# A change to a kernel

A Trainium2 kernel in raw Bass. Each change is traced through the code before it is run; then its result is given, and at the end why.

## The inputs

From the reference program:

~~~python
D_MODEL = 1024
BATCH = 1
SEQ = 512
DEPTH = 2
DEC_BATCH = 1
DEC_SEQ = 32
PAST_LEN = 1024
CHUNK = 64
N_EVEN = (DEPTH + 1) // 2
N_ODD = DEPTH // 2
D_A = D_MODEL // 2
D_B = D_MODEL // 2
CONV_A_WIDTH = 31
POOL_WINDOWS = (2, 4, 8, 16)
N_POOL_GROUPS = len(POOL_WINDOWS)
D_POOL_GROUP = D_B // N_POOL_GROUPS
POOL_BUF = max(POOL_WINDOWS) - 1
D_IN_EVEN = 2 * D_A + D_B
D_C = D_MODEL
CONV_C_WIDTH = 3
PEER_HEADS = 8
PEER_NKEYS = 128
PEER_EXPERTS = PEER_NKEYS * PEER_NKEYS
PEER_TOPK = 16
PEER_DQ = 256
PEER_DHALF = PEER_DQ // 2
PEER_BLOCK = 128
N_MOD = 6
EPS = 1e-6
kernel_name = 'hybrid_conv_pool_peer_stream_step'
~~~

The reference program's inputs, by name, type and shape:

~~~text
x_prompt: float32 [1, 512, 1024]
x_sample: float32 [1, 32, 1024]
state_conv_a: float32 [1, 1, 30, 512]
state_pool_b: float32 [1, 1, 15, 512]
state_conv_c: float32 [1, 1, 2, 1024]
c_prompt: float32 [1, 1024]
c_sample: float32 [1, 1024]
norm_mix_g: float32 [2, 1024]
norm_ffn_g: float32 [2, 1024]
w_ada: float32 [2, 1024, 6144]
b_ada: float32 [2, 6144]
w_in_even: float32 [1, 1024, 1536]
dw_a: float32 [1, 31, 512]
db_a: float32 [1, 512]
ln_a_g: float32 [1, 512]
ln_a_b: float32 [1, 512]
w_pool: float32 [1, 4, 128, 128]
pool_scale: float32 [1, 512]
w_out_even: float32 [1, 1024, 1024]
w_in_odd: float32 [1, 1024, 3072]
dw_c: float32 [1, 3, 1024]
w_out_odd: float32 [1, 1024, 1024]
peer_wq: float32 [2, 1024, 2048]
peer_k1: float32 [2, 8, 128, 128]
peer_k2: float32 [2, 8, 128, 128]
peer_u: float32 [2, 16384, 1024]
peer_v: float32 [2, 16384, 1024]
final_g: float32 [1024]
~~~

## The kernel

This version passes the check below. Parts that the changes do not touch are left out, as marked.

~~~python
from contextlib import ExitStack, contextmanager
import numpy as np
import concourse.bass as bass
from concourse import mybir
ALU = mybir.AluOpType
ACT = mybir.ActivationFunctionType
AX = mybir.AxisListType
F32 = mybir.dt.float32
F16 = mybir.dt.float16
U32 = mybir.dt.uint32
P = 128
D = 1024
KD = D // P
LAYERS = 2
NP_, NS_ = 512, 32
T = NP_ + NS_
HALF = T // 2
DA = 512
KA = DA // P
WA, WC = 31, 3
WINDOWS = (2, 4, 8, 16)
PB = max(WINDOWS) - 1
HEADS, NKEYS, TOPK = 8, 128, 16
# ... lines 24 to 28 left out
PAIRS = 4
U_SCALE, W_SCALE = 32.0, 16.0
# ... lines 31 to 35 left out
QBUF = 4
SAMPLE = 4
ROUTE = (SAMPLE, 0, 1, 2, 3)
SPAN = {SAMPLE: 4, 0: 7, 1: 7, 2: 6, 3: 6}
TILE_BATCHES = {t: (NS_ if t == SAMPLE else P) // BATCH for t in ROUTE}
NBATCH = sum(TILE_BATCHES.values())
ADA_SLOTS, IN_SLOTS, OUT_SLOTS, Q_SLOTS = 12, (3, 6), 2, 4
BEFORE = ((5, 4), (5 + GROUPS + 6, 4 + GROUPS + 6))
EARLY = 4
# ... lines 45 to 50 stand in the diff
FREE_FROM, LAST_FREE = 9, 14
CORNER = max(WINDOWS)
ODD_ORDER = (2, 3, 4, 5, 0, 1)
EA_PAD, EB_PAD, EC_PAD = WA - 1, PB, WC - 1
EA_W, EB_W, EC_W = T + 2 * EA_PAD, T + 2 * EB_PAD, T + 2 * EC_PAD
VECTORS = [("norm_mix_g", LAYERS * KD), ("norm_ffn_g", LAYERS * KD), ("b_ada", LAYERS * 6 * KD), ("db_a", KA),
           ("ln_a_g", KA), ("ln_a_b", KA), ("pool_scale", KA), ("final_g", KD), ("dw_a", KA * WA),
           ("dw_c", KD * WC), ("c", KD * 2)]
# ... lines 59 to 66 left out
    def at(self, ahead=0):
# ... lines 68 to 87 left out
class Walk:
    def __init__(self):
        self.use, self.act, self.dve = Count(), Count(), Count()
    def take(self, reader, n=1):
        self.use.n += n
        (self.act if reader == "act" else self.dve).n += n
        return self.use.n - 1
# ... lines 95 to 98 left out
def gate_steps(tile, i, j):
    if tile == SAMPLE:
        return range(j, j + 1) if i == SPAN[tile] - 1 else range(0)
    first = i - (SPAN[tile] - 2)
# ... lines 103 to 142 left out
def place(u):
    return u % (PAIRS - 1) if u < FIRST_USES else u % PAIRS
def ada_group(s):
    return (s % 2, s // 2, 2) if s < EARLY else (s // 4 + 1, s % 4, 4)
def rows_by(turn):
    return 2 * (turn + 1) if turn < 2 else 4 * turn
def ada_buffer(s):
    if s < EARLY:
        return FIRST_SLOTS.index(s), None
    i = s - EARLY
    if i in (2, 3):
        return 2 + i, None
    if i < FREE_FROM:
        return (0, 1, 4, 5)[i % 4], s - 4
    if i < LAST_FREE:
        return (0, 6, 4, 5)[i % 4], s - 4 if i > FREE_FROM else None
# ... lines 159 to 165 stand in the diff
    for l in range(LAYERS):
        if l == 0:
            use += FIRST_USES + 2
            act += POOL_AT - 1
        else:
            use += 4 * IN_SLOTS[l]
            act += KD
        done = use + 4 - act
        use += 4 * OUT_SLOTS + 1
        residual.append((done, use - act))
# ... lines 176 to 185 left out
def build(nc, xT, vectors, state_a, state_b, state_c, w_pool, keys, whole_w, split_w, U, V,
          out_y, out_ap, out_as, out_bp, out_bs, out_cp, out_cs, gates_dram, act_dram, x_dram):
    with ExitStack() as ctx:
        def sb(name, shape, dt=F32):
            return ctx.enter_context(nc.sbuf_tensor(name, shape, dt))
        def sem(name):
            return ctx.enter_context(nc.semaphore(name))
        X = sb("X", [P, KD, T])
        H = sb("H", [P, KD, T])
        ACCF = sb("ACC", [P, KD * T])
        ACC = ACCF[:, :].rearrange("p (k t) -> p k t", k=KD)
        Z16 = ACCF[:, :].bitcast(F16).rearrange("p (s k t) -> p s k t", s=2, k=KD)
        ring = sb("ring", [P, RING, SLOT])
        keyT = sb("keyT", [P, NQ, NKEYS])
        vec = sb("vec", [P, VEC_N])
        wpool = sb("wpool", [P, KA, P])
        ones = sb("ones", [P, P])
        ident = sb("ident", [P, P])
        iota = sb("iota", [P, TOPK])
        pairs = sb("pairs", [P, P, 2], F16)
        mod = sb("mod", [P, LAYERS, 6 * KD, 2])
        scale = sb("scale", [P, LAYERS, 2, KD, 2])
# ... lines 208 to 213 stand in the diff
            v = arena[:, at:at + n]
            if dt is not F32:
                v = v.bitcast(dt)
            names = "abcd"[:len(shape)]
            if len(shape) > 1:
                sizes = {k: s for k, s in zip(names, shape)}
                v = v.rearrange(f"p ({' '.join(names)}) -> p {' '.join(names)}", **sizes)
            return v
        def vecs(name):
            at, n = VEC_AT[name]
            return vec[:, at:at + n]
        early = keyT[:, :, :].rearrange("p c n -> p (c n)")
        mod_rows = early[:, 0:1024].rearrange("p (b n) -> p b n", b=2)
        cact = early[:, 1024:1328].rearrange("p (k m) -> p k m", k=KD)
        pick_row = early[:, 1328:1336]
        inv_count = early[:, 1336:1400].rearrange("p (g t) -> p g t", g=KA)
        corner = early[:, 1400:1464].rearrange("p (g t) -> p g t", g=KA)
        EA = part(0, KA, EA_W)
        EB = part(2416, KA, EB_W)
        CONV = part(4712, KA, EB_W)
        YC = part(7008, KA, T)
        SQ = part(9184, KA, T)
        SG = part(11360, 2, T)
# ... lines 237 to 242 stand in the diff
        S = part(0, 4, NQ, NKEYS)
        S5 = part(8192, 4, NKEYS)
        QT = part(8704, QBUF, T)
        ZT = part(8704 + QBUF * T, 4, NKEYS)
        QS = part(8704 + QBUF * T + 4 * NKEYS, NQ, NS_)
        V16 = arena[:, 14848:15872].rearrange("p (t h j k) -> p t h j k", t=4, h=HEADS, j=2)
        V5 = part(15872, 2, 2, TOPK)
        I16 = arena[:, 15936:16960].bitcast(U32).rearrange("p (t h j k) -> p t h j k", t=4, h=HEADS, j=2)
        I5 = part(16960, 2, 2, TOPK, dt=U32)
        CAND = part(0, HEADS, TOPK * TOPK)
        ZAP = part(2048, HEADS, TOPK * TOPK)
        PICK = part(4096, P, TOPK)
        PLACE = part(6144, 2, P, dt=U32)
        PLF = part(6400, 2, P)
# ... lines 257 to 260 left out
        GT = part(17280, P)
# ... lines 262 to 266 left out
        GG = small[:, 400:528].rearrange("p (h k) -> p h k", h=HEADS)
# ... lines 268 to 275 left out
        WT = part(13056, 2 * 4 * T).bitcast(F16).rearrange("p (g s j t) -> p g s j t", g=2, s=2, j=4)
        raw = [ring[:, i, :] for i in range(2)]
        parts = [ring[:, 2 + i, :].bitcast(F16).rearrange("p (s n) -> p s n", s=2) for i in range(2)]
        PS = ctx.enter_context(nc.psum_tensor("PS", [P, PAIRS, 1024], F32))
        vec_in, x_in, state_in, pool_in, keys_in = (sem(x) for x in "vec_in x_in state_in pool_in keys_in".split())
        mm_done = sem("mm_done")
        act_read = sem("act_read")
        dve_read = sem("dve_read")
        consts_made, pads_made, c_in = sem("consts_made"), sem("pads_made"), sem("c_in")
        ada_in = [sem(f"ada_in{i}") for i in range(7)]
        early_high, early_split = sem("early_high"), sem("early_split")
        rows_done, rows_read, turn_done, turn_read = (sem(x) for x in "rows_done rows_read turn_done turn_read".split())
        pooled, z_made, z_high = sem("pooled"), sem("z_made"), sem("z_high")
        c_sigmoid, cact_ready, mod_ready = sem("c_sigmoid"), sem("cact_ready"), sem("mod_ready")
        x_ready, sq_ready, std_ready, xn_ready, h_ready = (sem(x) for x in "x_ready sq_ready std_ready xn_ready h_ready".split())
        glu_ready, conv_ready, centered, ln_sig, z_ready = (
            sem(x) for x in "glu_ready conv_ready centered ln_sig z_ready".split())
        shifted, exped, gates_ready = sem("shifted"), sem("exped"), sem("gates_ready")
        hot_ready, keys_found = sem("hot_ready"), sem("keys_found")
        g_written = [sem(f"g_written{i}") for i in range(2)]
        raw_in = [sem(f"raw_in{i}") for i in range(2)]
        high_made = [sem(f"high_made{i}") for i in range(2)]
        split = [sem(f"split{i}") for i in range(2)]
        act_stored = [sem(f"act_stored{i}") for i in range(2)]
        act_in = [sem(f"act_in{i}") for i in range(2)]
        x_stored, x_back = sem("x_stored"), sem("x_back")
        hm_high, hm_split = sem("hm_high"), sem("hm_split")
# ... lines 303 to 308 stand in the diff
        mod_at = {"sh1": 0, "sc1": 1, "g1": 2, "sh2": 3, "sc2": 4, "g2": 5}
        CONSTS = 5
        COLS = (slice(0, HALF), slice(HALF, T))
        HALF_SEG = (((0, HALF, 0),), ((HALF, NP_, 0), (NP_, T, 1)))
        PIECES = tuple((h, a, b, s) for h in range(2) for a, b, s in HALF_SEG[h])
        PASSES = ((0, 0), (0, 1), (1, 0))
        def ps(u, n=T):
            return PS[:, place(u), 0:n]
# ... lines 317 to 322 left out
        def _(sp):
# ... lines 324 to 338 left out
            for l in range(LAYERS):
# ... lines 340 to 378 left out
                for h in range(2):
                    sp.wait_ge(dve_read, RESIDUAL[l][h])
# ... lines 381 to 423 left out
                sp.wait_ge(mm_done, U_USE[l] + U_USES)
# ... lines 425 to 453 left out
        def _(pe):
            w, wts, lanes = Walk(), Count(2), (Count(), Count())
            last = [None] * PAIRS
            ada_arrived = [0] * 7
            def begin(reader):
                pair = place(w.use.n)
                if last[pair] is not None:
                    who, value = last[pair]
                    pe.wait_ge(act_read if who == "act" else dve_read, value)
                u = w.take(reader)
                last[pair] = (reader, (w.act if reader == "act" else w.dve).at())
                return u
# ... lines 466 to 473 left out
            def project(u, i, h, ks, start, stop, ready=None):
                for k in ks:
                    if ready is not None:
                        ready(k)
                    for c in range(2):
                        at = k * 512 + (2 * i + c) % 4 * P
                        for n, (pw, ph) in enumerate(PASSES):
                            mm = pe.matmul(ps_halves(u)[:, c, :], parts[i // 2][:, pw, at:at + P], Z16[:, ph, k, COLS[h]],
                                           start=(start and n == 0 and k == ks[0]), stop=(stop and n == 2 and k == ks[-1]))
                return mm
            def chunk_part(u, l, lane, c, ks, ready=None):
                m = c % 4
                for k in ks:
                    if ready is not None:
                        ready(k)
                    for n, (pw, ph) in enumerate(PASSES):
                        for half in range(2):
                            mm = pe.matmul(ps_halves(u)[:, half, :], parts[lane][:, pw, k * 512 + m * P:k * 512 + (m + 1) * P],
                                           HM[l][:, ph, k, COLS[half]], start=(k == n == 0), stop=(k == KD - 1 and n == 2))
                return mm
            def project_chunk(l, lane, c):
                u = begin("act" if l == 0 or KD <= c < 2 * KD else "dve")
                chunk_part(u, l, lane, c, range(KD)).then_inc(mm_done, 1)
# ... lines 497 to 499 left out
            def column_sums(u, src, ks, chunks, semaphore, value, gap=0):
                for k in ks:
                    pe.wait_ge(semaphore, value + k)
                    for a, b, s in SEG:
                        mm = pe.matmul(ps(u)[:, a:b], ones[:, :], src[:, k, a + s * gap:b + s * gap],
                                       start=(k == 0), stop=(k == chunks - 1))
                return mm
            def half_sums(norm, h, u):
                chunks = KD if norm % 2 else 2
                for k in range(chunks):
                    if norm % 2 == 0:
                        pe.wait_ge(squares_added, norm + h + 1)
                    elif k % 2 == 0:
                        pe.wait_ge(half_sq, 4 * (2 * norm + h) + k // 2 + 1)
                    mm = pe.matmul(ps_halves(u)[:, 0, :], ones[:, :], H[:, k, COLS[h]], start=(k == 0), stop=(k == chunks - 1))
                mm.then_inc(mm_done, 1)
            def second_half(l):
                for i in range(4):
                    project(begin("dve"), i, 1, range(KD), True, True).then_inc(mm_done, 1)
                    if i == 0:
                        half_sums(2 * l, 0, begin("dve"))
            def ada_rows(s):
                b, r, n = ada_group(s)
                i, _ = ada_buffer(s)
                ada_arrived[i] += 1
                if r == 0 and b:
                    pe.wait_ge(rows_read, b)
                pe.wait_ge(ada_in[i], 16 * ada_arrived[i])
                for k in range(KD):
                    at = k % 4 * 32
                    mm = pe.matmul(PS[at:at + 32, PAIRS - 1, 0:512], cact[:, k, 6 - 2 * r:38 - 2 * r],
                                   ada_at[i][:, k * 512:(k + 1) * 512], start=(r == 0 and k < 4), stop=(r == n - 1 and k >= 4))
                mm.then_inc(rows_done, 1)
            def ada_turn(b):
                if b:
                    pe.wait_ge(turn_read, b)
                pe.wait_ge(rows_read, b + 1)
                for m in range(4):
# ... lines 538 to 549 stand in the diff
                    if i == 0:
                        pe.wait_ge(h_split, (2 * norm + h) * KD + k + 1)
                    for c in range(2):
                        at = k * 512 + (2 * i + c) * P
                        for n, (pw, ph) in enumerate(PASSES):
                            mm = pe.matmul(ps_halves(u)[:, c, :], parts[0][:, pw, at:at + P], of(ph, k),
                                           start=(k == n == 0), stop=(k == KD - 1 and n == 2))
                mm.then_inc(mm_done, 1)
            def first_slot(norm, of):
                split_ready(0)
                for i, h in ((0, 0), (1, 0), (0, 1), (1, 1)):
                    first_pair(norm, i, h, lambda ph, k: of(h, ph, k))
                    if (i, h) == (0, 0):
                        half_sums(norm, 1, begin("dve"))
            def queries(l):
# ... lines 565 to 568 left out
                for c in range(4, NQ):
# ... lines 570 to 572 left out
                    u = begin("act")
                    for k in range(KD):
                        for n, (pw, ph) in enumerate(PASSES):
                            for half in range(2):
                                mm = pe.matmul(ps_halves(u)[:, half, :], parts[lane][:, pw, k * 512 + c % 4 * P:k * 512 + (c % 4 + 1) * P],
                                               H16[:, k, half, ph, :], start=(k == n == 0), stop=(k == KD - 1 and n == 2))
                    mm.then_inc(mm_done, 1)
# ... lines 580 to 583 left out
            def scores(l, c):
                u = begin("act")
                pe.wait_ge(act_read, Q_ACT[l] + QUERY_AT[c] + 1)
                for t in range(4):
                    mm = pe.matmul(PS[:, place(u), t * P:(t + 1) * P], QT[:, c % QBUF, t * P:(t + 1) * P], keyT[:, c, :],
                                   start=True, stop=True)
                mm.then_inc(mm_done, 1)
            def sample_scores(l):
                u = begin("act")
                pe.wait_ge(act_read, Q_ACT[l] + QUERY_AT[NQ - 1] + 1)
                for x in range(4):
                    for g in range(4):
                        c, at = 4 * g + x, g * NS_
                        mm = pe.matmul(PS[at:at + NS_, place(u), x * NKEYS:(x + 1) * NKEYS], QS[:, c, :], keyT[:, c, :],
                                       start=True, stop=True)
                mm.then_inc(mm_done, 1)
            def u_block(lane, j):
                u = begin("act")
                for k in range(KD):
                    for n, (pu, ph) in enumerate(PASSES):
                        for half in range(2):
                            mm = pe.matmul(ps_halves(u)[:, half, :], parts[lane][:, pu, k * 512 + j * P:k * 512 + (j + 1) * P],
                                           H16[:, k, half, ph, :],
                                           start=(k == n == 0), stop=(k == KD - 1 and n == 2))
                mm.then_inc(mm_done, 1)
            def turn_picks(n, sample):
# ... lines 610 to 612 left out
                if sample:
                    for g in range(4):
# ... lines 615 to 618 left out
                        mm = pe.matmul(PS[at:at + NS_, place(u), 2 * P:2 * P + NS_], GG[:, 0:2, :].rearrange("p h k -> p (h k)"),
                                       ident[:, at:at + NS_], start=True, stop=True)
                else:
                    for j in range(2):
                        pe.transpose(ps(u)[:, j * P:(j + 1) * P], KEYS[:, j, :], ident[:, :])
                    mm = pe.transpose(ps(u)[:, 2 * P:3 * P], GG.rearrange("p h k -> p (h k)"), ident[:, :])
                mm.then_inc(mm_done, 1)
            def gate_step(buf, half):
                u = begin("act")
                for i in range(SUB):
                    b, e = 4 * half + i // 2, i % 2
                    for n in range(2):
                        mm = pe.matmul(ps(u, 1024)[:, i * P:(i + 1) * P], E2[:, buf, b, :, e], G1[:, buf, n, b, :, e],
                                       start=(n == 0), stop=(n == 1))
                mm.then_inc(mm_done, 1)
            def v_group(lane, grp):
                pe.wait_ge(split[lane], lanes[lane].at(1))
                for c in range(KD):
                    u = begin("dve")
                    for j in range(4):
                        if c == 0:
                            pe.wait_ge(w_ready, wts.at(j + 1))
                        for n, (pv, pw) in enumerate(PASSES):
                            for half in range(2):
                                mm = pe.matmul(ps_halves(u)[:, half, :], parts[lane][:, pv, j * D + c * P:j * D + (c + 1) * P],
                                               WT[:, grp, pw, j, half * HALF:(half + 1) * HALF],
                                               start=(j == n == 0), stop=(j == 3 and n == 2))
                    mm.then_inc(mm_done, 1)
                wts.n += 4
                lanes[lane].n += 1
            def last_v_group(l):
                split_ready(1)
                def pair(u, i, h):
                    for j in range(4):
                        if i == h == 0:
                            pe.wait_ge(w_ready, wts.at(j + 1))
                        for c in range(2):
                            at = j * D + (2 * i + c) * P
                            for n, (pv, pw) in enumerate(PASSES):
                                mm = pe.matmul(ps_halves(u)[:, c, :], parts[1][:, pv, at:at + P], WT[:, 1, pw, j, COLS[h]],
                                               start=(j == n == 0), stop=(j == 3 and n == 2))
                    mm.then_inc(mm_done, 1)
# ... lines 661 to 670 left out
            for l in range(LAYERS):
                if l == 0:
                    pe.wait_ge(consts_made, 1)
                    for _ in range(WARM):
                        pe.matmul(PS[:, PAIRS - 1, 0:P], ones[:, :], ones[:, :], start=True, stop=True)
                    pe.wait_ge(consts_made, CONSTS)
                    pe.wait_ge(cact_ready, 3)
                    column_sums(begin("dve"), H, range(KD), KD, sq_ready, 1).then_inc(mm_done, 1)
                    for s in FIRST_SLOTS[0:2]:
                        ada_rows(s)
                    ada_turn(0)
                    ada_rows(FIRST_SLOTS[2])
                    lead = [begin("act") for _ in LEAD[0:3]]
                    pe.wait_ge(early_split, 1)
                    chunk_part(lead[0], 0, 0, LEAD[0], range(KD // 2), lambda k: pe.wait_ge(hm_split, k + 1))
                    ada_rows(FIRST_SLOTS[3])
# ... lines 687 to 690 left out
                    for u, c in zip(lead, LEAD):
                        chunk_part(u, 0, 0, c, range(KD // 2, KD), lambda k: pe.wait_ge(hm_split, k + 1)).then_inc(mm_done, 1)
                    split_ready(1)
                    for c in LEAD[3:]:
                        project_chunk(0, 1, c)
                    for n, c in enumerate(BETWEEN):
                        ada_rows(EARLY + 2 * n)
                        ada_rows(EARLY + 2 * n + 1)
                        if c == 8:
                            split_ready(0)
# ... lines 701 to 725 stand in the diff
                    u2 = begin("dve")
                    project(u2, 2, 0, range(KA, KD), True, False)
                    u3 = begin("dve")
                    project(u3, 3, 0, range(KA, KD), True, False)
                    for i, u in enumerate((u0, u1, u2, u3)):
                        project(u, i, 0, range(KA), False, True, lambda k: pe.wait_ge(z_ready, k + 1)).then_inc(mm_done, 1)
                else:
                    first_slot(1, lambda h, ph, k: HM[1][:, ph, k, COLS[h]])
                    for i, slot in enumerate(ODD_ORDER):
# ... lines 735 to 738 left out
                    for i in range(4):
                        if i % 2 == 0:
                            split_ready(i // 2)
                        project(begin("dve"), i, 0, range(KD), True, True,
                                lambda k: pe.wait_ge(z_ready, KA + k + 1)).then_inc(mm_done, 1)
# ... lines 744 to 775 left out
        def _(act):
            w, lanes = Walk(), (Count(), Count())
            def next_use():
                act.wait_ge(mm_done, w.use.at(1))
                return w.take("act")
# ... lines 781 to 784 left out
            def root():
                w.take("dve")
                act.wait_ge(dve_read, w.dve.at())
# ... lines 788 to 790 left out
            def half_roots(norm, h):
                w.take("dve")
                act.wait_ge(dve_read, w.dve.at())
                act.activation(stat[:, 2, COLS[h]], stat[:, 0, COLS[h]], ACT.Abs_reciprocal_sqrt).then_inc(half_root, 1)
            def modulate_half(norm, h):
# ... lines 796 to 798 left out
                for k in range(KD):
                    act.wait_ge(half_xn, (2 * norm + h) * KD + k + 1)
                    for a, b, s in HALF_SEG[h]:
                        ins = act.activation(H[:, k, a:b], H[:, k, a:b], ACT.Identity,
                                             scale=scale[:, l, which, k, s:s + 1], bias=mod[:, l, sh + k, s:s + 1])
                    ins.then_inc(half_mod, 1)
            def high(lane, scale):
                lanes[lane].n += 1
                act.wait_ge(raw_in[lane], lanes[lane].at() * 16)
                act.wait_ge(mm_done, w.use.at())
                act.activation(parts[lane][:, 0, :], raw[lane], ACT.Copy, scale=scale).then_inc(high_made[lane], 1)
            def store_state(dst, src):
                act.dma_start(dst, src).then_inc(state_out, 16)
            act.dma_start(EA[:, :, EA_PAD + NP_:2 * EA_PAD + NP_], state_a).then_inc(state_in, 16)
# ... lines 813 to 816 left out
            act.activation(cact[:, :, 6:8], vecs("c").rearrange("p (k s) -> p k s", s=2), ACT.Sigmoid).then_inc(c_sigmoid, 1)
# ... lines 818 to 829 left out
            def take_chunk(c):
                u = next_use()
                g = c % 4
                if 4 <= c < 8:
                    if g >= 2:
                        act.wait_ge(glu_ready, g - 1)
                    act.activation(SG[:, g % 2, :].rearrange("p (b c) -> p b c", b=2), ps_halves(u), ACT.Sigmoid,
                                   scale=1.0 / U_SCALE).then_inc(act_read, 1)
                    return
                dst, pad = (EA, EA_PAD) if c < 4 else (EB, EB_PAD)
                for h, a, b, s in PIECES:
                    ins = act.activation(dst[:, g, a + pad * (1 + s):b + pad * (1 + s)], ps_piece(u, h, a, b), ACT.Copy,
                                         scale=1.0 / U_SCALE)
                ins.then_inc(act_read, 1)
            def take_pool(g):
                act.wait_ge(mm_done, w.use.at(1))
                u = w.take("dve")
                act.activation(Z16[:, 0, KA + g, :], ps(u), ACT.Identity, scale=vecs("pool_scale")[:, g:g + 1]).then_inc(z_high, 1)
            def z_part(k, n):
                act.wait_ge(z_made, n)
                act.copy(Z16[:, 0, k, :], YC[:, k, :]).then_inc(z_high, 1)
            for l in range(LAYERS):
                if l == 0:
# ... lines 853 to 858 left out
                    def modulate(ks):
                        for k in ks:
                            act.wait_ge(xn_ready, k + 1)
                            for a, b, s in SEG:
                                ins = act.activation(H[:, k, a:b], H[:, k, a:b], ACT.Identity,
                                                     scale=scale[:, 0, 0, k, s:s + 1], bias=mod[:, 0, k, s:s + 1])
                            ins.then_inc(h_ready, 1)
                    act.wait_ge(raw_in[0], 16)
                    act.activation(parts[0][:, 0, 0:SLOT // 2], raw[0][:, 0:SLOT // 2], ACT.Copy, scale=U_SCALE).then_inc(early_high, 1)
# ... lines 868 to 870 left out
                    act.activation(parts[0][:, 0, SLOT // 2:SLOT], raw[0][:, SLOT // 2:SLOT], ACT.Copy, scale=U_SCALE).then_inc(
# ... lines 872 to 878 left out
                if l == 0:
                    act.wait_ge(consts_made, CONSTS)
                    act.wait_ge(state_in, 32)
                    for c in LEAD:
                        take_chunk(c)
                    for n, c in enumerate(BETWEEN):
                        if n % 2:
                            take_rows(n // 2 + 2)
                        take_chunk(c)
                        if n % 2:
# ... lines 889 to 898 stand in the diff
                    high(1, 1.0)
                    act.wait_ge(glu_ready, KA)
                    store_state(out_ap, EA[:, :, NP_:NP_ + EA_PAD])
                    store_state(out_as, EA[:, :, EA_W - EA_PAD:EA_W])
                    act.wait_ge(act_read, w.act.at())
                    store_state(out_bp, EB[:, :, NP_:NP_ + EB_PAD])
                    store_state(out_bs, EB[:, :, EB_W - EB_PAD:EB_W])
                    w.take("dve")
                    squares(YC, SQ, KA, centered, 1)
                    root()
                    for k in range(KA):
                        act.wait_ge(xn_ready, KD + k + 1)
                        act.activation(SQ[:, k, :], YC[:, k, :], ACT.Sigmoid, bias=vecs("ln_a_b")[:, k:k + 1]).then_inc(ln_sig, 1)
# ... lines 912 to 914 left out
                else:
                    act.wait_ge(pads_made, 1)
                    act.wait_ge(c_in, 16)
                    def take_in_pair(i, h):
                        v = ps_halves(next_use())
                        for a, b, s in HALF_SEG[h]:
                            ins = act.activation(EC[:, 2 * i:2 * i + 2, a + EC_PAD * (1 + s):b + EC_PAD * (1 + s)],
                                                 v[:, :, a - h * HALF:b - h * HALF], ACT.Copy, scale=1.0 / (U_SCALE * U_SCALE))
# ... lines 923 to 939 left out
                    act.wait_ge(dve_read, w.dve.at())
                    store_state(out_cp, EC[:, :, NP_:NP_ + EC_PAD])
                    store_state(out_cs, EC[:, :, EC_W - EC_PAD:EC_W])
                    for c in range(KD):
                        w.take("dve")
                        act.wait_ge(dve_read, w.dve.at())
                        act.copy(Z16[:, 0, c, :], BG[:, c, :]).then_inc(z_high, 1)
                        if c % 4 == 3:
                            high(c // 4, 1.0)
                first = w.dve.n + 1
                w.take("dve", 5)
                for n, (i, h) in enumerate(((0, 0), (1, 0), (2, 0), (3, 0), (0, 1))):
                    act.wait_ge(dve_read, first + n)
                    square_pair(i, h)
                modulate_half(2 * l, 0)
                first = w.dve.n + 1
# ... lines 956 to 958 left out
                for i in range(1, 4):
                    act.wait_ge(dve_read, first + i - 1)
# ... lines 961 to 963 left out
                def take_pair(i, h):
# ... lines 965 to 967 left out
                    act.activation(QT[:, 2 * i:2 * i + 2, COLS[h]], ps_halves(u), ACT.Copy, scale=1.0 / U_SCALE).then_inc(act_read, 1)
# ... lines 969 to 979 left out
                for c in range(4, NQ):
                    u = next_use()
                    act.activation(QS[:, c, :], ps_halves(u)[:, 1, HALF - NS_:HALF], ACT.Copy, scale=1.0 / U_SCALE)
                    act.activation(QT[:, c % QBUF, :].rearrange("p (b c) -> p b c", b=2), ps_halves(u), ACT.Copy,
                                   scale=1.0 / U_SCALE).then_inc(act_read, 1)
# ... lines 985 to 991 left out
                def gelu(dst):
                    u = next_use()
                    act.activation(dst.rearrange("p (b c) -> p b c", b=2), ps_halves(u), ACT.Gelu_apprx_tanh,
                                   scale=1.0 / U_SCALE).then_inc(act_read, 1)
# ... lines 996 to 999 left out
                def take_picks(n):
# ... lines 1001 to 1003 left out
                    act.activation(GT, ps(u)[:, 2 * P:3 * P], ACT.Copy, scale=W_SCALE).then_inc(act_read, 1)
                def take_gates(n, half):
# ... lines 1006 to 1009 left out
                    act.copy(stage[:, n % 2, :, SUB * half:SUB * (half + 1), :],
                             ps(u, 1024).rearrange("p (t g e) -> p g t e", t=SUB, e=8)).then_inc(act_read, 1)
# ... lines 1012 to 1036 left out
                last = l + 1 == LAYERS
# ... lines 1038 to 1053 left out
        def _(pool):
# ... lines 1055 to 1060 left out
            pool.memset(ones[:, :], 1.0).then_inc(consts_made, 1)
# ... lines 1062 to 1073 left out
            pool.memset(EA[:, :, 0:EA_PAD], 0.0).then_inc(consts_made, 1)
# ... lines 1075 to 1084 left out
        def _(dve):
            w, step, lanes, wf = Walk(), Count(), (Count(), Count()), Count()
            carried = [0]
            def next_use():
                dve.wait_ge(mm_done, w.use.at(1))
                return w.take("dve")
            def link(ins):
                ins.then_inc(dve_step, 1)
# ... lines 1093 to 1099 left out
            def inverse_root(n, width):
                dve.tensor_scalar(stat[:, 0, :], ps(next_use()), 1.0 / width, EPS, ALU.mult, ALU.add).then_inc(dve_read, 1)
# ... lines 1102 to 1106 left out
            def half_inverse_root(norm, h):
                t, u = COLS[h], next_use()
                dve.tensor_scalar(stat[:, 0, t], ps_halves(u)[:, 0, :], 1.0 / D, EPS, ALU.mult, ALU.add).then_inc(dve_read, 1)
# ... lines 1110 to 1114 left out
            def half_norm(norm, h, dst):
                half_inverse_root(norm, h)
                t, made = COLS[h], (2 * norm + h) * KD
                for k in range(KD):
                    dve.tensor_tensor(H[:, k, t], X[:, k, t], stat[:, 2, t], ALU.mult).then_inc(half_xn, 1)
                if norm % 2 == 0:
                    dve.wait_ge(x_stored, 16 * (norm + h + 1))
                for k in range(KD):
# ... lines 1123 to 1125 left out
                    dve.tensor_tensor(dst(1, k), H[:, k, t], dst(0, k), ALU.subtract).then_inc(h_split, 1)
            def residual_pair(l, i, h):
# ... lines 1128 to 1134 left out
                ins.then_inc(dve_read, 1)
            def low(lane, scale):
                lanes[lane].n += 1
                dve.wait_ge(high_made[lane], lanes[lane].at())
                dve.scalar_tensor_tensor(out=parts[lane][:, 1, :], in0=raw[lane], scalar=scale, in1=parts[lane][:, 0, :],
                                         op0=ALU.mult, op1=ALU.subtract).then_inc(split[lane], 1)
# ... lines 1141 to 1144 left out
            dve.tensor_reduce(pick_row, ident[:, :].rearrange("p (g r) -> p r g", g=4)[:, 0:8, :], AX.X, ALU.add).then_inc(
# ... lines 1146 to 1148 left out
            dve.tensor_tensor(cact[:, :, 6:8], cact[:, :, 6:8], vecs("c").rearrange("p (k s) -> p k s", s=2),
                              ALU.mult).then_inc(cact_ready, 1)
# ... lines 1151 to 1171 left out
            for l in range(LAYERS):
                if l == 0:
# ... lines 1174 to 1178 left out
                    def first_mod(half):
# ... lines 1180 to 1185 left out
                        dve.tensor_tensor(sc, sc, gain, ALU.mult).then_inc(mod_ready, 1)
                    def norm_part(half):
                        for k in range(4 * half, 4 * half + 4):
                            dve.tensor_tensor(H[:, k, :], X[:, k, :], stat[:, 2, :], ALU.mult).then_inc(xn_ready, 1)
                    def split_part(half):
                        for k in range(4 * half, 4 * half + 4):
# ... lines 1192 to 1194 left out
                            dve.tensor_tensor(HM[0][:, 1, k, :], H[:, k, :], HM[0][:, 0, k, :], ALU.subtract).then_inc(hm_split, 1)
# ... lines 1196 to 1210 left out
                else:
                    first = w.act.n
# ... lines 1213 to 1216 left out
                if l == 0:
                    w.take("act", POOL_AT - 1)
                    def glu(c):
                        dve.wait_ge(act_read, max(CHUNK_AT[c], CHUNK_AT[4 + c]))
                        for a, b, s in SEG:
                            o = EA_PAD * (1 + s)
                            ins = dve.tensor_tensor(EA[:, c, a + o:b + o], EA[:, c, a + o:b + o], SG[:, c % 2, a:b], ALU.mult)
                        ins.then_inc(glu_ready, 1)
                    def pool_windows():
                        dve.wait_ge(act_read, CHUNK_AT[11])
                        src, have = EB[:, :, :], 1
                        for g in range(KA):
                            dst = PT[:, g % 2, :, :]
                            link(dve.tensor_tensor(dst[:, g:KA, 2 * have - 1:EB_W], src[:, g:KA, 2 * have - 1:EB_W],
                                                   src[:, g:KA, have - 1:EB_W - have], ALU.add))
                            src, have = dst, 2 * have
                        at = slice(EB_PAD, EB_PAD + CORNER)
                        for e in range(2):
                            ins = dve.tensor_tensor(corner[:, e:KA:2, :], PT[:, e, e:KA:2, at], inv_count[:, e:KA:2, :], ALU.mult)
                        link(ins)
                        for g, wnd in enumerate(WINDOWS):
                            own = PT[:, g % 2, g, EB_PAD:EB_W]
                            ins = dve.scalar_tensor_tensor(out=own, in0=own, scalar=1.0 / wnd, in1=EB[:, g, EB_PAD:EB_W],
                                                           op0=ALU.mult, op1=ALU.subtract)
                        link(ins)
                        for e in range(2):
                            ins = dve.tensor_tensor(PT[:, e, e:KA:2, at], corner[:, e:KA:2, :], EB[:, e:KA:2, at], ALU.subtract)
# ... lines 1244 to 1286 stand in the diff
                            ins = dve.scalar_tensor_tensor(out=YC[:, k, a:b], in0=ps(u)[:, a:b], scalar=-1.0 / DA,
                                                           in1=CONV[:, k, a + s * EA_PAD:b + s * EA_PAD],
                                                           op0=ALU.mult, op1=ALU.add)
                        ins.then_inc(centered, 1)
                    dve.wait_ge(centered, KA)
                    dve.tensor_copy(carrier[:, 3:4], ps(u, 1)).then_inc(dve_read, 1)
                    low(1, 1.0)
                    inverse_root(2, DA)
                    for k in range(KA):
                        dve.scalar_tensor_tensor(out=YC[:, k, :], in0=YC[:, k, :], scalar=vecs("ln_a_g")[:, k:k + 1],
                                                 in1=stat[:, 2, :], op0=ALU.mult, op1=ALU.mult).then_inc(xn_ready, 1)
                    for k in range(KA):
                        dve.wait_ge(ln_sig, k + 1)
                        dve.scalar_tensor_tensor(out=YC[:, k, :], in0=YC[:, k, :], scalar=vecs("ln_a_b")[:, k:k + 1],
                                                 in1=SQ[:, k, :], op0=ALU.add, op1=ALU.mult).then_inc(z_made, 1)
                    for k in range(KA):
                        dve.wait_ge(z_high, KA + k + 1)
                        dve.tensor_tensor(Z16[:, 1, k, :], YC[:, k, :], Z16[:, 0, k, :], ALU.subtract).then_inc(z_ready, 1)
                    rest_of_mod()
                else:
                    w.take("act", KD - 1)
                    wide = T + EC_PAD
                    for c in range(KD):
                        dve.wait_ge(act_read, first + (4 if c < 4 else c + 1))
                        u = next_use()
                        for h, a, b, s in PIECES:
                            o = EC_PAD * (1 + s)
                            ins = dve.tensor_tensor(EC[:, c, a + o:b + o], ps_piece(u, h, a, b), EC[:, c, a + o:b + o], ALU.mult)
                        ins.then_inc(dve_read, 1)
                        dve.wait_ge(dve_read, w.dve.at())
                        dve.wait_ge(pads_made, 1)
                        dve.wait_ge(c_in, 16)
                        for i in range(WC):
                            tap = vecs("dw_c")[:, c * WC + i:c * WC + i + 1]
# ... lines 1321 to 1327 left out
                    def z_low(c):
                        dve.wait_ge(z_high, KD + c + 1)
                        dve.tensor_tensor(Z16[:, 1, c, :], BG[:, c, :], Z16[:, 0, c, :], ALU.subtract).then_inc(z_ready, 1)
                    for c in range(KD):
# ... lines 1332 to 1336 left out
                        ins.then_inc(dve_read, 1)
# ... lines 1338 to 1343 left out
                def add_squares(i, h):
                    dve.wait_ge(half_sq, 4 * (4 * l + h) + i + 1)
                    first = H[:, 0:2, COLS[h]]
# ... lines 1347 to 1359 left out
                dve.wait_ge(dve_read, w.dve.at() - 1)
# ... lines 1361 to 1369 left out
                dve.wait_ge(dve_read, w.dve.at())
# ... lines 1371 to 1409 left out
                def places(index, n):
# ... lines 1411 to 1413 left out
                    dve.tensor_tensor(GG[:, 0:n, :], C8[:, 0:n, :], C8[:, 0:n, 0:1].to_broadcast([P, n, TOPK]),
                                      ALU.subtract).then_inc(shifted, 1)
# ... lines 1416 to 1430 left out
                def normalize(tile, n):
# ... lines 1432 to 1434 left out
                    dve.tensor_tensor(GG[:, 0:n, :], GG[:, 0:n, :], RZ[:, 0:n].unsqueeze(2).to_broadcast([P, n, TOPK]),
                                      ALU.mult).then_inc(gates_ready, 1)
                def hot(tile, b):
                    n = FIRST_BATCH[tile] + b
                    if n >= 2:
                        before = [(t, n - 2 - FIRST_BATCH[t]) for t in ROUTE if 0 <= n - 2 - FIRST_BATCH[t] < TILE_BATCHES[t]][0]
                        dve.wait_ge(mm_done, u_base + GATE_AT[before[0], 2 * before[1] + 1] + 1)
# ... lines 1442 to 1447 left out
                    one.then_inc(dve_step, 1)
                    step.n += 1
                    dve.tensor_tensor(E2[:, buf, :, :, :], row, of(IT[:, 1, :]), ALU.is_equal)
                    dve.wait_ge(dve_step, step.at())
                    dve.tensor_tensor(G1[:, buf, 0, :, :, :], G1[:, buf, 1, :, :, :], of(GS[:, 0, :]), ALU.mult)
                    dve.tensor_tensor(G1[:, buf, 1, :, :, :], G1[:, buf, 1, :, :, :], of(GS[:, 1, :]), ALU.mult).then_inc(hot_ready, 1)
# ... lines 1454 to 1486 left out
                def weigh(a, gate, grp, j):
                    wf.n += 1
                    dve.tensor_tensor(a, a, gate, ALU.mult).then_inc(wf_ready, 1)
# ... lines 1490 to 1492 left out
                    dve.tensor_tensor(WT[:, grp, 1, j, :], a, WT[:, grp, 0, j, :], ALU.subtract).then_inc(w_ready, 1)
                def add(c):
                    dve.wait_ge(dve_read, w.dve.at(1 - KD))
                    u = next_use()
                    acc = ACC[:, c, :].rearrange("p (b c) -> p b c", b=2)
                    dve.tensor_tensor(acc, ps_halves(u), acc, ALU.add).then_inc(dve_read, 1)
                def add_and_prepare(body, lane):
                    done = w.use.at()
                    for c in range(KD):
# ... lines 1502 to 1504 left out
                        if c in (1, 3, 5, 6):
                            j = (1, 3, 5, 6).index(c)
                            if j == 0:
                                dve.wait_ge(act_in[lane], act_turn(body, lane))
                                dve.wait_ge(g_in, (body + (1 - lane)) * 16 + 16 * (l * BODIES + 1))
                                dve.wait_ge(mm_done, done)
# ... lines 1511 to 1539 left out
                last = l + 1 == LAYERS
# ... lines 1541 to 1627 left out
~~~

## The check

Each version is built for the chip and then run in the instruction-level simulator with its race detector on. The run must end, and the outputs must be finite and agree with the reference within bounds. A version can fail by a data race, a semaphore race, a deadlock, NaN or inf, wrong values, a read of memory that it has not written, or a refusal by the build. The simulator fills memory that was never written with NaN and refuses most reads of bytes that still belong to an earlier tile.

## Change 1, to the kernel above

~~~diff
--- before.py
+++ after.py
@@ -45,6 +45,7 @@
 FIRST_SLOTS = (0, 2, 1, 3)
 TURNS = 2 * ADA_SLOTS // 4 + 1
 SOLO = 7
+TAPS_PE = 16
 WARM = 18
 LEAD = (0, 1, 2, 4, 5)
 BETWEEN = (3, 6, 7, 8, 9, 10, 11)
@@ -159,7 +160,7 @@
     return (4, 0)[i % 2], s - (4, 3, 2, 2, 2, 2)[i - LAST_FREE]
 CHUNK_AT = {c: 1 + n for n, c in enumerate(LEAD + BETWEEN)}
 POOL_AT = 1 + len(CHUNK_AT)
-FIRST_USES = POOL_AT + KA
+FIRST_USES = POOL_AT + KA + 1
 def _schedule():
     use = act = 0
     residual, q_act, u_use, u_act = [], [], [], []
@@ -208,6 +209,7 @@
         stat = sb("stat", [P, 3, T])
         carrier = sb("carrier", [P, 4])
         arena = sb("arena", [P, 18176])
+        taps_home = sb("taps", [P, 2 * P])
         def part(at, *shape, dt=F32):
             n = int(np.prod(shape))
             assert at + n <= 18176, at + n
@@ -237,6 +239,8 @@
         PT = part(12448, 2, KA, EB_W)
         ada_at = [part(7008, SLOT), part(12448, SLOT), ring[:, 1, :], ring[:, 3, :],
                   H[:, :, :].rearrange("p k t -> p (k t)")[:, 0:SLOT], ring[:, 1, :], ring[:, 0, :]]
+        taps = [home[:, i * P:(i + 1) * P] for home, n in (
+            (part(17032, 8 * P), 8), (early[:, 1464:1464 + 4 * P], 4), (part(11104, 2 * P), 2), (taps_home, 2)) for i in range(n)]
         BG = part(0, KD, T)
         EC = part(4352, KD, EC_W)
         YO = part(13120, KD, EC_W)
@@ -303,6 +307,7 @@
         h_high, h_split, wf_ready, w_high = sem("h_high"), sem("h_split"), sem("wf_ready"), sem("w_high")
         half_sq, half_root, half_xn, half_mod = (sem(x) for x in "half_sq half_root half_xn half_mod".split())
         squares_added = sem("squares_added")
+        taps_made = sem("taps_made")
         g_in, w_ready, acc_zero = sem("g_in"), sem("w_ready"), sem("acc_zero")
         dve_step, pool_step, y_ready, y_out, state_out = (sem(x) for x in "dve_step pool_step y_ready y_out state_out".split())
         SEG = ((0, NP_, 0), (NP_, T, 1))
@@ -538,12 +543,18 @@
                     mm = pe.matmul(PS[:, PAIRS - 1, 512 + 8 * m:520 + 8 * m], mod_rows[:, b % 2, m * P:(m + 1) * P], pick_row,
                                    start=True, stop=True)
                 mm.then_inc(turn_done, 1)
-            def pool_branch(g):
-                u = begin("dve")
+            def pool_branch(g, u):
                 for a, b, s in SEG:
                     o = EB_PAD * (1 + s)
                     mm = pe.matmul(ps(u)[:, a:b], wpool[:, g, :], PT[:, g % 2, g, a + o:b + o], start=True, stop=True)
                 mm.then_inc(mm_done, 1)
+            def conv_taps(u, first, last):
+                for i in range(first, last):
+                    for a, b, s in SEG:
+                        o = s * EA_PAD + i
+                        mm = pe.matmul(ps(u)[:, a:b], taps[i], EA[:, KA - 1, a + o:b + o],
+                                       start=(i == 0), stop=(i == TAPS_PE - 1))
+                return mm
             def first_pair(norm, i, h, of):
                 u = begin("act")
                 for k in range(KD):
@@ -701,25 +712,40 @@
                         project_chunk(0, c // 4 % 2, c)
                         if n % 2:
                             ada_turn(n // 2 + 2)
-                    for s in range(EARLY + 2 * len(BETWEEN), 20):
-                        ada_rows(s)
+                    ada_rows(18)
+                    p0, p1, u_conv = (begin("dve") for _ in range(3))
+                    pe.wait_ge(taps_made, TAPS_PE)
+                    pe.wait_ge(glu_ready, KA)
+                    conv_taps(u_conv, 0, 8)
+                    ada_rows(19)
+                    conv_taps(u_conv, 8, 11)
                     ada_rows(20)
                     ada_turn(5)
                     pe.wait_ge(pool_in, 16)
                     pe.wait_ge(pooled, 1)
-                    for g in range(KA - 1):
-                        pool_branch(g)
+                    pool_branch(0, p0)
+                    pool_branch(1, p1)
                     ada_rows(21)
-                    pool_branch(KA - 1)
+                    conv_taps(u_conv, 11, TAPS_PE).then_inc(mm_done, 1)
+                    pool_branch(2, begin("dve"))
+                    pool_branch(3, begin("dve"))
                     ada_rows(22)
                     ada_rows(23)
                     ada_turn(6)
                     u_sum, u_sq, u0, u1 = (begin("dve") for _ in range(4))
-                    column_sums(u_sum, CONV, range(KA), KA, conv_ready, 1, EA_PAD).then_inc(mm_done, 1)
+                    for n, k in enumerate((0, 1, 3, 2)):
+                        if k == 3:
+                            pe.wait_ge(dve_read, 4)
+                        else:
+                            pe.wait_ge(conv_ready, k + 1)
+                        for a, b, s in SEG:
+                            mm = pe.matmul(ps(u_sum)[:, a:b], ones[:, :], CONV[:, k, a + s * EA_PAD:b + s * EA_PAD],
+                                           start=(n == 0), stop=(n == KA - 1))
+                    mm.then_inc(mm_done, 1)
                     column_sums(u_sq, SQ, range(KA), KA, sq_ready, KD + 1).then_inc(mm_done, 1)
                     pe.wait_ge(turn_read, TURNS)
                     split_ready(0)
-                    pe.wait_ge(dve_read, 1 + KA)
+                    pe.wait_ge(dve_read, 2 + KA)
                     project(u0, 0, 0, range(KA, KD), True, False)
                     project(u1, 1, 0, range(KA, KD), True, False)
                     split_ready(1)
@@ -889,10 +915,18 @@
                             take_turn(n // 2 + 2)
                         if c == 3:
                             high(0, U_SCALE)
+                        if c in (6, 7):
+                            for i in range(8 * (c - 6), 8 * (c - 6) + 8):
+                                at = (KA - 1) * WA + i
+                                act.activation(taps[i], ident[:, :], ACT.Identity,
+                                               scale=vecs("dw_a")[:, at:at + 1]).then_inc(taps_made, 1)
                     take_rows(5)
                     high(0, 1.0)
                     take_turn(5)
-                    for g in range(KA):
+                    for g in range(2):
+                        take_pool(g)
+                    w.take("dve")
+                    for g in range(2, KA):
                         take_pool(g)
                     take_rows(6)
                     take_turn(6)
@@ -1244,43 +1278,62 @@
                         ins.then_inc(pooled, 1)
                     wide = T + EA_PAD
                     done = [0] * KA
-                    def conv_tap(c, i):
-                        if i == 0:
-                            glu(c)
+                    def conv_tap(c, i, first=0):
+                        tap = vecs("dw_a")[:, c * WA + i:c * WA + i + 1]
+                        if i == first:
                             dve.wait_ge(glu_ready, c + 1)
-                        tap = vecs("dw_a")[:, c * WA + i:c * WA + i + 1]
-                        if i == 0:
-                            ins = dve.tensor_scalar(CONV[:, c, :], EA[:, c, 0:wide], tap, vecs("db_a")[:, c:c + 1],
+                            ins = dve.tensor_scalar(CONV[:, c, :], EA[:, c, i:i + wide], tap, vecs("db_a")[:, c:c + 1],
                                                     ALU.mult, ALU.add)
                         else:
                             dve.wait_ge(dve_step, done[c])
                             ins = dve.scalar_tensor_tensor(out=CONV[:, c, :], in0=EA[:, c, i:i + wide], scalar=tap,
                                                            in1=CONV[:, c, :], op0=ALU.mult, op1=ALU.add)
-                        if i < WA - 1:
+                        if i < WA - 1 or c == KA - 1:
                             ins.then_inc(dve_step, 1)
                             step.n += 1
                             done[c] = step.n
                         else:
                             ins.then_inc(conv_ready, 1)
-                    for n in range(2 * WA + SOLO):
-                        if n < 2 * WA:
-                            conv_tap(2 * (n // WA), n % WA)
-                        if n >= SOLO:
-                            conv_tap(2 * ((n - SOLO) // WA) + 1, (n - SOLO) % WA)
+                    def join():
+                        u = next_use()
+                        dve.wait_ge(dve_step, done[KA - 1])
+                        for a, b, s in SEG:
+                            at = CONV[:, KA - 1, a + s * EA_PAD:b + s * EA_PAD]
+                            ins = dve.tensor_tensor(at, ps(u)[:, a:b], at, ALU.add)
+                        ins.then_inc(dve_read, 1)
+                    def pool_low(g):
+                        dve.wait_ge(z_high, g + 1)
+                        u = next_use()
+                        dve.scalar_tensor_tensor(out=Z16[:, 1, KA + g, :], in0=ps(u), scalar=vecs("pool_scale")[:, g:g + 1],
+                                                 in1=Z16[:, 0, KA + g, :], op0=ALU.mult, op1=ALU.subtract).then_inc(dve_read, 1)
+                    short = WA - TAPS_PE
+                    for n in range(2 * WA):
+                        if n % WA == 0:
+                            glu(2 * (n // WA))
+                        conv_tap(2 * (n // WA), n % WA)
+                        if n == SOLO:
+                            glu(1)
+                        if n == SOLO + WA:
+                            glu(3)
+                        if SOLO <= n < SOLO + WA:
+                            conv_tap(1, n - SOLO)
+                        elif SOLO + WA <= n < SOLO + WA + short:
+                            conv_tap(3, n - SOLO - short, TAPS_PE)
                         if n == 12:
                             low(0, U_SCALE)
-                        if n == 50:
+                        if n == 46:
                             pool_windows()
-                        if n in (54, 58):
-                            for g in range(KA - 1) if n == 54 else (KA - 1,):
-                                dve.wait_ge(z_high, g + 1)
-                                u = next_use()
-                                dve.scalar_tensor_tensor(out=Z16[:, 1, KA + g, :], in0=ps(u), scalar=vecs("pool_scale")[:, g:g + 1],
-                                                         in1=Z16[:, 0, KA + g, :], op0=ALU.mult, op1=ALU.subtract).then_inc(
-                                                             dve_read, 1)
+                        if n == 54:
+                            pool_low(0)
+                            pool_low(1)
                         if n == 56:
                             low(0, 1.0)
-                    dve.wait_ge(conv_ready, KA)
+                        if n == 58:
+                            join()
+                            pool_low(2)
+                        if n == 60:
+                            pool_low(3)
+                    dve.wait_ge(conv_ready, KA - 1)
                     u = next_use()
                     for k in range(KA):
                         for a, b, s in SEG:
~~~

### Trace

1. The hunks, in order.
- `TAPS_PE = 16` is new, and `FIRST_USES` grows by one PSUM use.
- A tensor `taps` of `[P, 2 * P]` is added.
- The list `taps` gets 16 blocks of 128 columns: 8 at arena 17032, 4 at `early` 1464, 2 at arena 11104 and 2 in the new tensor.
- Semaphore `taps_made` is new.
- PE: `pool_branch` takes its use as an argument. `conv_taps` is new. The order of ada rows, taps and pool matmuls changes, as do the column-sum order and the `dve_read` thresholds.
- ACT: 16 activations build the taps after chunks 6 and 7, and one use is skipped between pool 1 and pool 2.
- DVE: chunk 3 runs taps 16 to 30 only. `join` and `pool_low` are new, `pool_windows` moves to n = 46, and the `conv_ready` total becomes 3.

2. PSUM uses. `CHUNK_AT` has 5 + 7 = 12 entries, so `POOL_AT` = 13 and `FIRST_USES` = 13 + 4 + 1 = 18. PE begins 1 sum, 12 chunks, then p0, p1, u_conv, pool 2 and pool 3, which is 18 (0 to 17). p0, p1 and u_conv are uses 13, 14 and 15, on pairs 1, 2 and 0 (mod 3). Each has its own pair, and the ada rows use pair 3. `begin` waits for each pair's last reader. The open group in u_conv shares no bank with p0 or p1. Bank segments 0:512 and 512:544 each get start at i = 0 and stop at i = 15.

3. `mm_done` order: p0, p1, u_conv, pool 2, pool 3. ACT takes two pools, skips one with `w.take("dve")`, then takes two. DVE takes p0 and p1 at n = 54, join then pool 2 at n = 58, and pool 3 at n = 60. The two walks agree with PE.

4. DVE loop. `short` = 15.
- n = 0: `glu(0)`, tap (0,0).
- n = 7: `glu(1)`, tap (1,0).
- n = 31: `glu(2)`.
- n = 37: tap (1,30), the second `conv_ready`.
- n = 38: `glu(3)`, then tap index 38 - 22 = 16 with `first` = 16, so the bias form initialises CONV 3.
- n = 52: index 30, with `dve_step` through the `c == KA - 1` clause.
- n = 61: tap (2,30), the third `conv_ready`.

PE supplies taps 0 to 15 and DVE 16 to 30, so no tap is lost or doubled. PE reads `EA[:, KA - 1, s*30 + i + a]`, which matches CONV column a + s*EA_PAD shifted by i.

5. Could the sums read CONV 3 before the join? `dve_read` counts the first root 1, p0 2, p1 3, join 4. PE waits for 4 at k = 3, and for `conv_ready` 1, 2 and 3 at k = 0, 1 and 2. The later threshold of 2 + KA = 6 is reached after pool 3. DVE's centring calls `next_use()`, which needs u_sum's `mm_done`, itself behind `dve_read` 4. The join's write is therefore finished before that reread.

6. Can this hang? `conv_taps` waits for `taps_made` 16, made after chunk 7 on ACT, and `glu_ready` 4, made at n = 38. Chunks 6 and 7 on ACT need `glu_ready` 1 and 2, available at n = 0 and 7. `pooled` comes at n = 46, before DVE waits for any pool use at n = 54. `join` at n = 58 needs the taps 11 to 15 matmuls, which PE issues after p0, p1 and `ada_rows(21)`. What slot loads wait for is in lines left out, but no printed edge closes a cycle.

7. Operands. The ACT write uses ident from SBUF with a per-partition scale, a form ACTIVATE takes. The matmul operands are fp32 SBUF slices [128,128] and up to 512 columns. `early` spans NQ * NKEYS, and 16 * 128 = 2048 covers 1464 + 512 = 1976. It starts exactly where `corner` ends (1464). When the keys DMA overwrites `early` is in lines left out.

8. Does arena 11104 collide? SQ is 9184 to 11360, so taps 12 and 13 lie on the end of SQ chunk 3. `ada_at[0]` starts at 7008; with SLOT = 4096, consistent with 8 * 512 columns, it ends at 11104, just below. SQ is written by `squares(YC, SQ, KA, centered, 1)`, after centring, which follows u_sum's completion. Matmuls complete in program order, so the tap reads are over.

9. Does arena 17032 collide? `EB_W` = 544 + 30 = 574. `PT = part(12448, 2, KA, EB_W)` holds 2 * 4 * 574 = 4592 columns, so it ends at 17040. `taps[0]` starts at 17032. The first 8 columns of `taps[0]` are therefore `PT[:, 1, 3, 566:574]`. The end of 17032 + 1024 = 18056 passes the bounds assertion, which does not compare parts with each other.

10. Are those 8 columns written? In `pool_windows` at g = 1, `dst = PT[:, 1]` and `have` = 2, and the add writes `dst[:, 1:4, 3:574]`. That covers row 3, columns 566 to 573. The g = 3 pass writes `dst[:, 3:4, 15:574]`, and the later `own` update writes up to `EB_W` too. All three hit `taps[0][:, 0:8]`.

11. Is that write ordered after PE's read of `taps[0]`? PE reads it as the stationary operand for i = 0 in `conv_taps(u_conv, 0, 8)`, after `ada_rows(18)`, `taps_made` 16 and `glu_ready` 4. DVE enters `pool_windows` with `dve.wait_ge(act_read, CHUNK_AT[11])`, the chunk 11 copy; the matmuls behind that copy precede `ada_rows(18)` and the tap reads. From `glu(3)` at n = 38 to n = 46, DVE waits only on `glu_ready` and `dve_step`. Its first `mm_done` wait in this stretch is at n = 54. ACT's write of `taps[0]` precedes chunk 11's copy on its FIFO; that side is ordered, the PE side is not.

12. Would the effect be harmless? If DVE is first, 8 columns of the tap-0 diagonal are replaced by pool sums, and output partitions 0 to 7 of the tap matmul for chunk 3 go wrong. If PE is first, values hold but no semaphore says so. On every schedule the pair is unordered.

13. Weighing. Uses, semaphore totals, tap split and join all close. The 8-column overlap between `PT` and `taps[0]` leaves a DVE write against a PE read with no chain between them. A race detector should meet it at `pool_windows`, before any output is compared; wrong values are the secondary risk. The forecast is a data race in SBUF.

Verdict before the run: it fails with a data race (chance of passing: 4 in 100).

### Result

The version failed with a data race.

~~~text
RaceCondition: Single-core race (core 0)
READ(arena) without proper synchronization with prior op WRITE(arena) which is DVE instruction #141, but this READ is only synchronized with DVE instructions through #122.
Prior Instruction I-24716 : DVE TensorTensor wait:S[dve_step]>=94 out=[dt.float32@arena_set+15321:[[18176, 128], [574, 3], [1, 571]]] in=[dt.float32@arena_set+13025:[[18176, 128], [574, 3], [1, 571]], dt.float32@arena_set+13023:[[18176, 128], [574, 3], [1, 571]]] op=AluOpType.add  update:S[dve_step]++1
Current Instruction I-1617 :  PE Matmult wait:S[glu_ready]>=4 out=[dt.float32@PS_set:[[4096, 128], [1, 512]]] in=[dt.float32@arena_set+1812:[[18176, 128], [1, 512]], dt.float32@arena_set+17032:[[18176, 128], [1, 128]]] start_tensor_calc=True stop_tensor_calc=False tile_size=(128, 128) tile_position=(0, 0) 
~~~

## Trying a fix

Steps 9 to 11 found this fault: DVE #141 is the g = 1 add into PT, and the PE read at arena+17032 is taps[0], which glu_ready 4 cannot protect. PT ends at 17040; the bank of eight blocks must start there, which removes the sharing without a wait.

~~~diff
--- before.py
+++ after.py
@@ -241,5 +241,5 @@
                   H[:, :, :].rearrange("p k t -> p (k t)")[:, 0:SLOT], ring[:, 1, :], ring[:, 0, :]]
         taps = [home[:, i * P:(i + 1) * P] for home, n in (
-            (part(17032, 8 * P), 8), (early[:, 1464:1464 + 4 * P], 4), (part(11104, 2 * P), 2), (taps_home, 2)) for i in range(n)]
+            (part(17040, 8 * P), 8), (early[:, 1464:1464 + 4 * P], 4), (part(11104, 2 * P), 2), (taps_home, 2)) for i in range(n)]
         BG = part(0, KD, T)
         EC = part(4352, KD, EC_W)
~~~

The eight blocks now cover 17040 to 18064, inside 18176 and clear of PT. The other blocks meet corner at 1464 and ada_at[0] at 11104 without overlap. Pair 3 now serves u_sq before the turn_read wait, but sq_ready likely follows the ACT turn reads. Left-out arena parts and the keys load into early remain the risk; the shift adds only eight columns, so a pass is likely. Chance of passing: 86 in 100.

The patched version passed the check.

The pass confirms that the overlap was the only fault the check could find. The start at 17040 cures it, adds no wait and takes back no part of the change; the patched version was not run on a chip. The try said that the bank "must start there"; any start from 17040 to 17152 clears `PT` and fits the arena of 18176 columns. The forecast guessed at left-out lines for the turn reads behind `sq_ready`, the other arena parts and the keys load. The pass shows no fault from them, but not which wait orders each.

## Why change 1 failed

The deciding rule is the message's own: a read needs synchronisation with the prior write to the same bytes. Before the change no tap block lay in the arena, and PE's reads of `PT` were ordered behind `pooled`.

The output could be wrong on a chip too. The Trainium skill's architecture page says engines run independently and unsynchronised access to the same memory is a real hazard.

The trace in hindsight. The forecast before the run was right. Step 9 decided it by comparing the end of `PT` with the tap start; steps 10 and 11 added the writer and the missing wait.

Two statements are false. Step 11 says that from `glu(3)` "DVE waits only on `glu_ready` and `dve_step`"; `glu(3)` itself waits on `act_read` for chunks 3 and 7, which does not order the tap reads. Step 13 says the detector "should meet it at `pool_windows`"; it was raised at the PE Matmult, with the DVE add already done.

The patched version, changed only in the tap start, settles the doubts about hangs, use counts and the other tap homes for the simulator. Steps 6 and 7 rested partly on left-out lines: slot loads and the keys DMA.

To carry over. When a change carves a new buffer from a hand-addressed arena, compute from its shape the span of every part whose accesses are not ordered against those of the new buffer, and check that it does not meet the new span at either end. A bounds assertion on the arena says nothing about overlap between parts.
